# A change to a kernel

A Trainium2 kernel in Tile. Each change is traced through the code before it is run; then its result is given, and at the end why.

## The inputs

From the reference program:

~~~python
D_MODEL = 1024
BATCH = 1
SEQ = 512
DEPTH = 1
N_MOD = 6
EPS = 1e-6
GM_CHUNK = 128
GM_HEAD = 128
GM_GROUPS = D_MODEL // GM_HEAD
GM_WIDTH = GM_GROUPS * GM_HEAD
SSM_INNER = 2 * D_MODEL
SSM_HEAD_DIM = 64
SSM_HEADS = SSM_INNER // SSM_HEAD_DIM
SSM_GROUPS = 8
SSM_STATE = 128
SSM_CONV = 4
SSM_CHUNK = 128
CONV_DIM = SSM_INNER + 2 * SSM_GROUPS * SSM_STATE
D_FF = 4 * D_MODEL
IN_SIZES = (GM_WIDTH, GM_WIDTH, SSM_INNER, CONV_DIM, SSM_HEADS, D_MODEL, D_MODEL)
IN_WIDTH = sum(IN_SIZES)
kernel_name = 'hybrid_sgu_ssd_block'
_drawn_inputs = setup_inputs
def setup_inputs(seed: int = 0) -> dict:
    key = jax.random.key(seed)
    ks = jax.random.split(key, 22)
    f = jnp.float32
    L = DEPTH
    def nrm(k, shape, fan_in):
        return jax.random.normal(k, shape, f) * (fan_in ** -0.5)
    x = jax.random.normal(ks[0], (BATCH, SEQ, D_MODEL), f)
    c = jax.random.normal(ks[1], (BATCH, D_MODEL), f)
    w_mod = 0.5 * nrm(ks[2], (L, D_MODEL, N_MOD * D_MODEL), D_MODEL)
    b_mod = 0.01 * jax.random.normal(ks[3], (L, N_MOD * D_MODEL), f)
    w_in = nrm(ks[4], (L, D_MODEL, IN_WIDTH), D_MODEL)
    gm_norm_w = 1.0 + 0.05 * jax.random.normal(ks[5], (L, GM_WIDTH), f)
    gm_ws = nrm(ks[6], (L, GM_GROUPS, GM_CHUNK, GM_CHUNK), GM_CHUNK)
    gm_bs = 1.0 + 0.1 * jax.random.normal(ks[7], (L, GM_GROUPS, GM_CHUNK), f)
    conv_w = nrm(ks[8], (L, SSM_CONV, CONV_DIM), SSM_CONV)
    conv_b = 0.01 * jax.random.normal(ks[9], (L, CONV_DIM), f)
    dt0 = jnp.exp(jax.random.uniform(ks[10], (L, SSM_HEADS), f,
                                     minval=math.log(1e-3), maxval=math.log(1e-1)))
    dt_bias = dt0 + jnp.log(-jnp.expm1(-dt0))
    a_log = jnp.log(jax.random.uniform(ks[11], (L, SSM_HEADS), f, minval=1.0, maxval=16.0))
    d_skip = 1.0 + 0.1 * jax.random.normal(ks[12], (L, SSM_HEADS), f)
    ssm_norm_w = 1.0 + 0.05 * jax.random.normal(ks[13], (L, SSM_INNER), f)
    w_branch_gm = nrm(ks[14], (L, GM_WIDTH, D_MODEL), GM_WIDTH)
    w_branch_ssm = nrm(ks[15], (L, SSM_INNER, D_MODEL), SSM_INNER)
    w_out = nrm(ks[16], (L, D_MODEL, D_MODEL), D_MODEL)
    w_ff1 = nrm(ks[17], (L, D_MODEL, D_FF), D_MODEL)
    w_ff2 = nrm(ks[18], (L, D_FF, D_MODEL), D_FF)
    final_norm_w = 1.0 + 0.05 * jax.random.normal(ks[19], (D_MODEL,), f)
    return {'x': x, 'c': c, 'w_mod': w_mod, 'b_mod': b_mod, 'w_in': w_in,
            'gm_norm_w': gm_norm_w, 'gm_ws': gm_ws, 'gm_bs': gm_bs,
            'conv_w': conv_w, 'conv_b': conv_b, 'dt_bias': dt_bias, 'a_log': a_log,
            'd_skip': d_skip, 'ssm_norm_w': ssm_norm_w, 'w_branch_gm': w_branch_gm,
            'w_branch_ssm': w_branch_ssm, 'w_out': w_out, 'w_ff1': w_ff1,
            'w_ff2': w_ff2, 'final_norm_w': final_norm_w}
def setup_inputs(seed=0):
    import zlib
    import numpy as np
    out = dict(_drawn_inputs(seed))
    spreads = {}
    factors = {'b_mod': 3.513,
     'gm_norm_w': 23.216,
     'gm_bs': 4.868,
     'conv_b': 8.0,
     'd_skip': 6.935,
     'ssm_norm_w': 6.747}
    for name, (base, spread) in spreads.items():
        noise = np.random.default_rng([zlib.crc32(name.encode()), seed]).standard_normal(out[name].shape)
        drawn = base * np.exp(spread * noise) if base else spread * noise
        out[name] = jnp.asarray(drawn.astype(out[name].dtype))
    for name, factor in factors.items():
        out[name] = (out[name] * factor).astype(out[name].dtype)
    return out
~~~

## The kernel

This version passes the check below. Parts that the changes do not touch are left out, as marked.

~~~python
from contextlib import ExitStack
import concourse.bass as bass
import concourse.tile as tile
from concourse import mybir
from concourse.masks import make_identity
from concourse._compat import with_exitstack
F32 = mybir.dt.float32
F32R = mybir.dt.float32r
AF = mybir.ActivationFunctionType
ALU = mybir.AluOpType
PSUM = bass.MemoryType.PSUM
DRAM = bass.MemoryType.DRAM
P = 128
S = 512
D = 1024
NT = S // P
KB = D // P
DFF = 4096
EPS = 1e-6
NH = 32
# ... lines 21 to 33 stand in the diff
    drm = ctx.enter_context(tc.tile_pool(name="drm", bufs=1, space=DRAM))
    uid = [0]
    def nm(s):
        uid[0] += 1
        return f"{s}_{uid[0]}"
    def const(shape, name, dt=F32):
        return cst.tile(shape, dt, tag=name, name=name)
    def blk(name, dt=F32, n=512):
        return big.tile([P, n], dt, tag="b", name=nm(name), bufs=NB)
    def small(name, n):
        return big.tile([P, n], F32, tag="sm", name=nm(name), bufs=16)
    def wide(name):
        return big.tile([P, 1024], F32, tag="cr", name=nm(name), bufs=4)
    def rawt(name):
        return big.tile([P, 2048], F32, tag="raw", name=nm(name), bufs=3)
    def whl():
        H = big.tile([P, 1024], F32R, tag="wH", name=nm("wH"), bufs=4)
        L = big.tile([P, 1024], F32R, tag="wL", name=nm("wL"), bufs=4)
        return H, L
    def mm_bank():
        return psp.tile([P, 512], F32, tag="mm", name=nm("mm"), bufs=5)
    def sx_bank():
        return psp.tile([P, 512], F32, tag="sx", name=nm("sx"), bufs=3)
    def mul(o, a, b):
        dve.tensor_tensor(o, in0=a, in1=b, op=ALU.mult)
    def add(o, a, b):
        dve.tensor_tensor(o, in0=a, in1=b, op=ALU.add)
    def stt(o, a, s, b, op0, op1):
        dve.scalar_tensor_tensor(o, in0=a, scalar=s, in1=b, op0=op0, op1=op1)
    def low(L, src, H, eng=None):
        (eng or dve).tensor_tensor(L, in0=src, in1=H.bitcast(F32), op=ALU.subtract)
    def split(src, name):
        H, L = blk(name + "H", F32R), blk(name + "L", F32R)
# ... lines 67 to 85 stand in the diff
        wpos[key] = len(wreq)
# ... lines 87 to 92 stand in the diff
        for v in views:
            n = v.shape[1]
            sp.dma_start(rv[:, :, o:o + n], v.rearrange("(k p) n -> p k n", p=P))
            o += n
        Hs, Ls = [], []
# ... lines 98 to 104 stand in the diff
    def weight(key):
        i = wpos[key]
        while wnext[0] < min(len(wreq), i + 1 + AHEAD):
            emit_w(wnext[0])
            wnext[0] += 1
        Hs, Ls, h = wdone.pop(key)
        def get(k, a, b):
# ... lines 112 to 122 stand in the diff
    W = w_in[0]
    for h in range(2):
        want(("v1", h), [W[h * 512:(h + 1) * 512, OV + 512:OV + 1024]], (4, 512))
# ... lines 126 to 133 left out
    for g in range(8):
        want(("bc", g), [W[:, OB + g * P:OB + (g + 1) * P], W[:, OC + g * P:OC + (g + 1) * P]], (8, 256))
        want(("xs", g), [W[:, OX + g * 256:OX + (g + 1) * 256]], (8, 256))
        want(("z", g), [W[:, OZ + g * 256:OZ + (g + 1) * 256]], (8, 256))
# ... lines 138 to 144 stand in the diff
            want(("wo", n, h), [w_out[0][h * 512:(h + 1) * 512, n * 512:(n + 1) * 512]], (4, 512))
    for f in range(2):
        for j in range(8):
            c0 = f * 2048 + j * 256
# ... lines 149 to 151 left out
                r0 = f * 2048 + q * 512
                want(("f2", f, n, q), [w_ff2[0][r0:r0 + 512, n * 512:(n + 1) * 512]], (4, 512))
    crow = const([KB, P], "crow")
# ... lines 155 to 185 stand in the diff
    pool.affine_select(out=sel, in_=ones, compare_op=ALU.is_ge, fill=0.0, base=-(P - 1),
# ... lines 187 to 202 stand in the diff
        r2 = small("rstd", 1)
# ... lines 204 to 211 stand in the diff
            sqacc(accs[:, i:i + 1], p)
# ... lines 213 to 305 stand in the diff
        act.activation(vt[t][0], vps[t], AF.Gelu_apprx_tanh)
    uT = [None] * 8
    for j in range(3):
        uT[5 + j] = blk("u")
        act.activation(uT[5 + j], ups[j], AF.Gelu_apprx_tanh)
    vps = [mm_bank() for _ in range(NT)]
    for h in range(2):
        w = weight(("v1", h))
        for k in range(4):
            wh, wl = w(k, 0, 512)
            kk = 4 * h + k
# ... lines 317 to 320 left out
        vt[t][1] = blk("v")
# ... lines 322 to 327 left out
    later(0, v_norm)
    tick()
    cols = const([P, 96], "cols")
    wcol = const([P, P], "wcol")
# ... lines 332 to 393 stand in the diff
        later(3 + i // 2, lambda g=g: spatial(g))
    for j in range(3):
        w = weight(("u", j))
        for b in range(2):
# ... lines 398 to 402 left out
            else:
                dve.tensor_scalar(dtr, in0=ps[0:NH, :], scalar1=dtb, scalar2=None, op0=ALU.add)
            tick()
    cumd = drm.tile([NH, S], F32, name="cumd")
    ecumd = drm.tile([NH, S], F32, name="ecumd")
# ... lines 408 to 417 stand in the diff
        dve.reciprocal(q, q)
        s = blk("s")[0:NH]
        mul(s, e, q)
        mul(q, s, s)
# ... lines 422 to 432 left out
        cum = blk("cum")[0:NH]
        dve.tensor_tensor_scan(cum, keep, s, 0.0, ALU.mult, ALU.add)
        act.activation(e, cum, AF.Exp)
        sp.dma_start(cumd, cum)
        sp.dma_start(ecumd, e)
# ... lines 438 to 452 stand in the diff
            act.activation(elast, lv, AF.Exp)
        later(5, to_tok)
        later(6, lasts)
    later(1, dt_phase)
# ... lines 457 to 478 left out
        act.activation(o, ps, AF.Identity, bias=cols[:, 64 + ch:65 + ch], scale=wcol[:, 96 + ch:97 + ch])
# ... lines 480 to 484 left out
    yb = []
# ... lines 486 to 507 left out
    def ssd_group(g):
        dec, ecum = decay.pop(g)
        st_ = {}
# ... lines 511 to 524 stand in the diff
                mul(v, ps.unsqueeze(1).broadcast_to([P, 2, S]), v)
        def x_tok(b):
            h0 = 4 * g + 2 * b
# ... lines 528 to 534 stand in the diff
            pool.tensor_tensor(xw.rearrange("p (n h d) -> p n h d", n=3, h=2),
                               in0=xd[:, 0:384].rearrange("p (n h d) -> p n h d", n=3, h=2),
                               in1=wend[:, 0:3, h0:h0 + 2].unsqueeze(3).broadcast_to([P, 3, 2, 64]), op=ALU.mult)
            st_["xd", b], st_["xw", b] = xd, xw
        def states(b):
# ... lines 540 to 546 stand in the diff
            for n in (1, 2):
                for j in range(2):
                    o = n * P + j * 64
                    stt(st[:, o:o + 64], st[:, o - P:o - P + 64], elast[:, n, h0 + j:h0 + j + 1], us[:, o:o + 64],
                        ALU.mult, ALU.add)
            st_["s", b] = st
        def intra(b):
# ... lines 554 to 560 stand in the diff
            k = 2 * g + b
            stt(y, y, dcol[:, k:k + 1], ia, ALU.mult, ALU.add)
# ... lines 563 to 569 stand in the diff
            pool.tensor_tensor(y[:, P:], in0=y[:, P:], in1=e[:, P:], op=ALU.add)
            mul(y, y, st_["z", b])
            sq = st_["z", b]
            act.activation(sq, y, AF.Square)
            if b:
                pool.tensor_tensor(sq, in0=sq, in1=st_["z", 0], op=ALU.add)
                st_["q"] = split(sq, "sq")
# ... lines 577 to 584 stand in the diff
            for b in range(2):
                y = st_["x", b]
                stt(y, y, cols[:, 32 + 2 * g + b:33 + 2 * g + b], ri, ALU.mult, ALU.mult)
# ... lines 588 to 594 left out
        w = weight(("xs", g))
        for b in range(2):
            ps = mm_bank()
# ... lines 598 to 604 stand in the diff
        w = weight(("z", g))
        for b in range(2):
            ps = mm_bank()
# ... lines 608 to 621 stand in the diff
        for b in range(2):
# ... lines 623 to 643 stand in the diff
            add(gb[m], gb[m], pa[m])
            H, L = split(gb[m], "mx")
            mH.append(H)
            mL.append(L)
    x1 = [[None, None] for _ in range(NT)]
# ... lines 649 to 652 left out
        x1[t] = [xr[t][:, 0:512], xr[t][:, 512:1024]]
    def rowload(src, name):
        o = [blk(name), blk(name)]
        for n in range(2):
            sp.dma_start(o[n], src[n * 512:(n + 1) * 512].partition_broadcast(P))
# ... lines 658 to 665 stand in the diff
        add(x1[t][n], x1[t][n], q)
        sqacc(ss2[:, t, n:n + 1], x1[t][n])
    def norm2(t):
        ss = small("ss", 1)
        add(ss, ss2[:, t, 0:1], ss2[:, t, 1:2])
# ... lines 671 to 693 stand in the diff
    ws = [weight(("wo", 0, h)) for h in range(2)]
    pss = [mm_bank(), mm_bank(), mm_bank(), sx_bank()]
    for k in range(KB):
# ... lines 697 to 700 left out
    ws = [weight(("wo", 1, h)) for h in range(2)]
    xns = {}
    for t in range(NT):
# ... lines 704 to 715 stand in the diff
        mul(r, r, r)
# ... lines 717 to 736 stand in the diff
        if f == 0:
            ws = [weight(("f1", f, j)) for j in range(2)]
            pss = [mm_bank() for _ in range(4)]
# ... lines 740 to 747 stand in the diff
        for j in range(j0, 8):
            w = weight(("f1", f, j))
            for b in range(2):
                ps = mm_bank()
                projA(ps, w, b * P, h2H, h2L)
                hidden(ps)
        if f == 1:
            fnw = rowload(final_norm_w, "fnw")
# ... lines 756 to 774 stand in the diff
_INS = ['x', 'c', 'w_mod', 'b_mod', 'w_in', 'gm_norm_w', 'gm_ws', 'gm_bs', 'conv_w', 'conv_b', 'dt_bias',
        'a_log', 'd_skip', 'ssm_norm_w', 'w_branch_gm', 'w_branch_ssm', 'w_out', 'w_ff1', 'w_ff2', 'final_norm_w']
_OUTS = [((1, 512, 1024), 'float32')]
def kernel(**inputs):
# ... lines 779 to 785 left out
    for name in _INS:
        a = _np.ascontiguousarray(inputs[name])
        arrays[f"in_{name}_dram"] = a
        args.append(nc.dram_tensor(f"in_{name}_dram", a.shape, _mybir.dt.from_np(a.dtype), kind="ExternalInput").ap())
    for i, (shape, dtype) in enumerate(_OUTS):
        dt = _mybir.dt.from_np(_np.dtype(dtype))
        args.append(nc.dram_tensor(f"out_{i}_dram", shape, dt, kind="ExternalOutput").ap())
# ... lines 793 to 797 left out
~~~

## The check

Each version is built for the chip and then run in the instruction-level simulator with its race detector on. The run must end, and the outputs must be finite and agree with the reference within bounds. A version can fail by a data race, a semaphore race, a deadlock, NaN or inf, wrong values, a read of memory that it has not written, or a refusal by the build. The simulator fills memory that was never written with NaN and refuses most reads of bytes that still belong to an earlier tile. Tile gives a tile its slot at its first write; tiles of one tag take their slots in the order in which the code first writes them, while other ready work may be reordered; a deadlock over slots is found when the kernel is built.

## Change 1, to the kernel above

~~~diff
--- before.py
+++ after.py
@@ -21,13 +21,30 @@
 MASKED = -30000.0
 OU, OV, OZ, OX, OB, OC, ODT, OGA, OGB = 0, 1024, 2048, 4096, 6144, 7168, 8192, 8224, 9248
 AHEAD = 2
-NB = 59
+SPIN = 16
+POOL_L = {("v1", 0), ("v1", 1), ("u", 0), ("u", 1), ("u", 2), ("wo", 1, 0), ("wo", 1, 1), ("f1", 0, 0), ("f1", 0, 1)}
+NB = 43
 @with_exitstack
 def hybrid_block(ctx: ExitStack, tc: tile.TileContext, x, c, w_mod, b_mod, w_in, gm_norm_w, gm_ws,
                  gm_bs, conv_w, conv_b, dt_bias, a_log, d_skip, ssm_norm_w, w_branch_gm,
                  w_branch_ssm, w_out, w_ff1, w_ff2, final_norm_w, out):
     nc = tc.nc
-    pe, dve, act, pool, sp = nc.tensor, nc.vector, nc.scalar, nc.gpsimd, nc.sync
+    pool, sp = nc.gpsimd, nc.sync
+    class InOrder:
+        def __init__(self, eng, on):
+            self.eng, self.on, self.last = eng, on, None
+        def __getattr__(self, name):
+            fn = getattr(self.eng, name)
+            def call(*a, **k):
+                r = fn(*a, **k)
+                if self.on and self.last is not None:
+                    tc.add_manual_dep(r.ins, self.last.name,
+                                      mybir.DependencyInfo(mybir.DependencyClass.NoSync, mybir.DependencyReason.DATA),
+                                      reason="order")
+                self.last = r.ins
+                return r
+            return call
+    pe, dve, act = InOrder(nc.tensor, True), InOrder(nc.vector, True), InOrder(nc.scalar, True)
     cst = ctx.enter_context(tc.tile_pool(name="cst", bufs=1))
     big = ctx.enter_context(tc.tile_pool(name="big", bufs=1))
     psp = ctx.enter_context(tc.tile_pool(name="psp", bufs=1, space=PSUM))
@@ -67,19 +84,19 @@
         act.copy(H, src)
         low(L, src, H)
         return H, L
+    mm, tr = pe.matmul, pe.transpose
     pend, unit = [], [0]
     def later(n, fn):
         pend.append((unit[0] + n, fn))
-    def tick(n=1):
-        for _ in range(n):
-            unit[0] += 1
-            while True:
-                due = [e for e in pend if e[0] <= unit[0]]
-                if not due:
-                    break
-                for e in due:
-                    pend.remove(e)
-                    e[1]()
+    def tick(n=0.5):
+        unit[0] += n
+        while True:
+            due = [e for e in pend if e[0] <= unit[0]]
+            if not due:
+                break
+            for e in due:
+                pend.remove(e)
+                e[1]()
     wreq, wpos, wdone = [], {}, {}
     wnext = [0]
     def want(key, views, shape):
@@ -87,6 +104,7 @@
         wreq.append((key, views, shape))
     def emit_w(i):
         key, views, (nk, ncol) = wreq[i]
+        leng = pool if key in POOL_L else dve
         raw = rawt("raw")
         rv = raw.rearrange("p (k n) -> p k n", k=nk)
         o = 0
@@ -98,7 +116,7 @@
         for j in range(2):
             H, L = whl()
             act.copy(H, raw[:, j * 1024:(j + 1) * 1024])
-            low(L, raw[:, j * 1024:(j + 1) * 1024], H)
+            low(L, raw[:, j * 1024:(j + 1) * 1024], H, leng)
             Hs.append(H.rearrange("p (k n) -> p k n", n=ncol))
             Ls.append(L.rearrange("p (k n) -> p k n", n=ncol))
         wdone[key] = (Hs, Ls, nk // 2)
@@ -112,11 +130,13 @@
             return Hs[k // h][:, k % h, a:b], Ls[k // h][:, k % h, a:b]
         return get
     def mm3(ps, lh, ll, rh, rl, first, last):
-        pe.matmul(ps, lhsT=lh, rhs=rh, start=first, stop=False)
-        pe.matmul(ps, lhsT=lh, rhs=rl, start=False, stop=False)
-        pe.matmul(ps, lhsT=ll, rhs=rh, start=False, stop=last)
-    def projA(ps, w, col, actH, actL, nk=KB, k0=0, first=True, last=True, t0=0, t1=S):
+        mm(ps, lhsT=lh, rhs=rh, start=first, stop=False)
+        mm(ps, lhsT=lh, rhs=rl, start=False, stop=False)
+        mm(ps, lhsT=ll, rhs=rh, start=False, stop=last)
+    def projA(ps, w, col, actH, actL, nk=KB, k0=0, first=True, last=True, t0=0, t1=S, halfway=True):
         for k in range(nk):
+            if k == 4 and halfway:
+                tick()
             lh, ll = w(k, col, col + P)
             mm3(ps[:, t0:t1], lh, ll, actH[k0 + k][:, t0:t1], actL[k0 + k][:, t0:t1],
                 first and k == 0, last and k == nk - 1)
@@ -138,7 +158,7 @@
     for j in range(4):
         want(("gb", j), [W[:, OGB + j * 256:OGB + (j + 1) * 256]], (8, 256))
     for j in range(4):
-        for h in range(2):
+        for h in (1, 0):
             want(("ssm", j, h), [w_branch_ssm[0][h * D:(h + 1) * D, j * 256:(j + 1) * 256]], (8, 256))
     for n in range(2):
         for h in range(2):
@@ -155,31 +175,29 @@
     sp.dma_start(crow, c.rearrange("a (r p) -> (a r) p", p=P))
     brow = const([48, P], "brow")
     pool.dma_start(brow, b_mod[0].rearrange("(r p) -> r p", p=P))
+    def mod_load(k, halves=(0, 1), raw=None):
+        if raw is None:
+            raw = rawt("mod").rearrange("p (a k b) -> p a k b", k=8, a=2)
+        for j in halves:
+            c0 = j * D + k * P
+            sp.dma_start(raw[:, j], w_mod[0][:, c0:c0 + P].rearrange("(k p) n -> p k n", p=P))
+        return raw
+    modraw = [mod_load(0)]
     xt = []
     for t in range(NT):
         xt.append([blk("x"), blk("x")])
         for j in range(2):
             sp.dma_start(xt[t][j], x[0, t * P:(t + 1) * P, j * 512:(j + 1) * 512])
-    def mod_load(k, pieces):
-        raw = rawt("mod").rearrange("p (k a b) -> p k a b", k=8, a=2)
-        n = KB // pieces
-        for i in range(pieces):
-            for j in range(2):
-                c0 = j * D + k * P
-                sp.dma_start(raw[:, i * n:(i + 1) * n, j, :],
-                             w_mod[0][i * n * P:(i + 1) * n * P, c0:c0 + P].rearrange("(k p) n -> p k n", p=P))
-        return raw
     C0 = OU + 640
     def start_load(k):
         raw = wide("w0")
         sp.dma_start(raw[:, 0:896], W[k * P:(k + 1) * P, C0:C0 + 896])
         return raw
-    modraw = [mod_load(0, 2)]
     startraw = [start_load(0)]
+    ones = const([P, P], "ones")
+    dve.memset(ones, 1.0)
     ident = const([P, P], "ident")
     make_identity(nc, ident)
-    ones = const([P, P], "ones")
-    dve.memset(ones, 1.0)
     onesr = const([P, P], "onesr", F32R)
     dve.tensor_copy(onesr, ones)
     sel = const([P, P], "sel")
@@ -187,16 +205,10 @@
                        pattern=[[0, P]], channel_multiplier=1)
     epsc = const([P, 1], "epsc")
     dve.memset(epsc, EPS)
-    cps = sx_bank()
-    pe.transpose(out=cps[:, 0:KB], in_=crow, identity=ident[0:KB, 0:KB])
-    cact = const([P, KB], "cact")
-    act.activation(cact, cps[:, 0:KB], AF.Silu)
-    cps = sx_bank()
-    pe.transpose(out=cps[:, 16:64], in_=brow, identity=ident[0:48, 0:48])
-    bmod = const([P, 48], "bmod")
-    dve.tensor_copy(bmod, cps[:, 16:64])
-    bmod1 = const([P, 48], "bmod1")
-    dve.tensor_scalar(bmod1, in0=bmod, scalar1=1.0, scalar2=None, op0=ALU.add)
+    spinps = sx_bank()
+    def spin(n):
+        for _ in range(n):
+            mm(spinps[:, 0:P], lhsT=ones, rhs=ones, start=True, stop=True)
     def rstd_of(ss, n):
         r = small("rstd", 1)
         act.activation(r, ss, AF.Sqrt, bias=epsc, scale=1.0 / n)
@@ -204,8 +216,7 @@
         dve.reciprocal(r2, r)
         return r2
     def sqacc(dst, p):
-        j = blk("junk")
-        act.activation(j, p, AF.Square, accum_out=dst)
+        act.activation(blk("junk")[:, 0:p.shape[1]], p, AF.Square, accum_out=dst)
     def sumsq(parts):
         accs = small("acc", len(parts))
         for i, p in enumerate(parts):
@@ -213,93 +224,177 @@
         ss = small("ss", 1)
         add(ss, accs[:, 0:1], accs[:, 1:2])
         return ss
-    tps = [mm_bank() for _ in range(5)] + [sx_bank() for _ in range(3)]
+    spin(5)
+    cps = sx_bank()
+    tr(out=cps[:, 0:KB], in_=crow, identity=ident[0:KB, 0:KB])
+    cact = const([P, KB], "cact")
+    act.activation(cact, cps[:, 0:KB], AF.Silu)
+    act.activation(small("r", 1), epsc, AF.Sqrt)
+    spin(4)
+    tr(out=cps[:, 16:64], in_=brow, identity=ident[0:48, 0:48])
+    bmod, bmod1 = const([P, 48], "bmod"), const([P, 48], "bmod1")
+    dve.tensor_copy(bmod, cps[:, 16:64])
+    dve.tensor_scalar(bmod1, in0=bmod, scalar1=1.0, scalar2=None, op0=ALU.add)
+    spin(SPIN)
+    accs_ = {}
+    def mod_acc(k, j0=0, j1=KB):
+        raw = modraw[k]
+        if j0 == 0:
+            accs_[k] = [blk("acc")[:, 0:256] for _ in range(2)]
+        for j in range(j0, j1):
+            a = accs_[k][j % 2].rearrange("p (a b) -> p a b", a=2)
+            if j < 2:
+                dve.tensor_scalar(a, in0=raw[:, :, j, :], scalar1=cact[:, j:j + 1], scalar2=None, op0=ALU.mult)
+            else:
+                stt(a, raw[:, :, j, :], cact[:, j:j + 1], a, ALU.mult, ALU.add)
+        if j1 == KB:
+            add(accs_[k][0], accs_[k][0], accs_[k][1])
+    def mod_cols(k, mps):
+        acc = accs_[k][0]
+        for a in range(2):
+            mm(mps[:, a:a + 1], lhsT=acc[:, a * P:(a + 1) * P], rhs=ones[:, 0:1], start=True, stop=True)
+    def mod_add(k, mps):
+        shc, scc = small("shc", 1), small("scc", 1)
+        add(scc, mps[:, 1:2], bmod1[:, 8 + k:9 + k])
+        add(shc, mps[:, 0:1], bmod[:, k:k + 1])
+        return shc, scc
+    def wide_pair(name):
+        pair = [big.tile([P, KB, S], F32R, tag=f"hh{i}", name=nm(name), bufs=1) for i in range(2)]
+        return pair, [pair[0][:, k, :] for k in range(KB)], [pair[1][:, k, :] for k in range(KB)]
+    _, hH, hL = wide_pair("h")
+    wstart = {}
+    def start_H(k):
+        wstart[k] = whl()
+        act.copy(wstart[k][0][:, 0:896], startraw[k][:, 0:896])
+    def start_L(k):
+        H, L = wstart[k]
+        return pool.tensor_tensor(L[:, 0:896], in0=startraw[k][:, 0:896], in1=H[:, 0:896].bitcast(F32),
+                                  op=ALU.subtract).ins
+    def xn_t(ps, k, t):
+        tr(out=ps[:, t * P:(t + 1) * P], in_=xt[t][k // 4][:, (k % 4) * P:(k % 4 + 1) * P], identity=ident)
+    mps0 = sx_bank()
+    tps = [mm_bank(), mm_bank()]
+    xnT = [None] + [blk("xnT") for _ in range(KB - 1)]
+    accx = [small("acc", 2) for _ in range(NT)]
+    ssx = [small("ss", 1) for _ in range(NT)]
+    sqx = [small("sq", 1) for _ in range(NT)]
+    rs = [small("rstd", 1) for _ in range(NT)]
+    def xsq(t, j):
+        sqacc(accx[t][:, j:j + 1], xt[t][j])
+    def xsum(t):
+        add(ssx[t], accx[t][:, 0:1], accx[t][:, 1:2])
+    def xsqrt(t):
+        act.activation(sqx[t], ssx[t], AF.Sqrt, bias=epsc, scale=1.0 / D)
+    def xn(t):
+        dve.reciprocal(rs[t], sqx[t])
+        dve.tensor_scalar(xt[t][0], in0=xt[t][0], scalar1=rs[t], scalar2=None, op0=ALU.mult)
+        for k in range(2):
+            xn_t(tps[k], k, t)
+    xsq(0, 0)
+    xsq(0, 1)
+    mod_acc(0, 0, 5)
+    xsum(0)
+    xsqrt(0)
+    xsq(1, 0)
+    xsq(1, 1)
+    mod_acc(0, 5, KB)
+    xsum(1)
+    xn(0)
+    mod_cols(0, mps0)
+    xsq(2, 0)
+    xsqrt(1)
+    xsq(2, 1)
+    xn(1)
+    spin(3)
+    xsum(2)
+    xsq(3, 0)
+    xsqrt(2)
+    xsq(3, 1)
+    xn(2)
+    mc = mod_add(0, mps0)
+    spin(3)
+    xsum(3)
+    xsqrt(3)
+    start_H(0)
+    start_L(0)
+    xn(3)
+    spin(3)
+    def mod_H(k, xk):
+        act.activation(hH[k], xk, AF.Identity, bias=mc[0], scale=mc[1])
+    def mod_f(k, xk):
+        hf = blk("h")
+        dve.tensor_scalar(hf, in0=xk, scalar1=mc[1], scalar2=mc[0], op0=ALU.mult, op1=ALU.add)
+        return hf
+    mod_H(0, tps[0])
+    hf = mod_f(0, tps[0])
+    dve.tensor_copy(xnT[1], tps[1])
+    low(hL[0], hf, hH[0])
+    for k in range(1, KB):
+        modraw.append(mod_load(k))
+        startraw.append(start_load(k))
     for t in range(NT):
-        r = rstd_of(sumsq(xt[t]), D)
-        for j in range(2):
-            dve.tensor_scalar(xt[t][j], in0=xt[t][j], scalar1=r, scalar2=None, op0=ALU.mult)
-        for k in range(KB):
-            pe.transpose(out=tps[k][:, t * P:(t + 1) * P], in_=xt[t][k // 4][:, (k % 4) * P:(k % 4 + 1) * P],
-                         identity=ident)
-    xnT = []
-    for k in range(KB):
-        xnT.append(blk("xnT"))
-        if k % 2:
-            act.copy(xnT[k], tps[k])
-        else:
-            dve.tensor_copy(xnT[k], tps[k])
-    hH, hL = [], []
+        act.mul(xt[t][1], xt[t][1], rs[t])
+    mod_acc(1)
+    start_H(1)
+    start_L(1)
     vps = [mm_bank() for _ in range(NT)]
     ups = [mm_bank(), sx_bank(), sx_bank()]
-    wstart = {}
-    def start_split(k):
-        raw = startraw[k]
-        H, L = whl()
-        act.copy(H[:, 0:896], raw[:, 0:896])
-        low(L[:, 0:896], raw[:, 0:896], H[:, 0:896], pool)
-        wstart[k] = (H, L)
-    accs_ = {}
-    def mod_acc(k):
-        raw = modraw[k]
-        acc = blk("acc")[:, 0:256]
-        accv = acc.rearrange("p (a b) -> p a b", a=2)
-        dve.tensor_scalar(accv, in0=raw[:, 0], scalar1=cact[:, 0:1], scalar2=None, op0=ALU.mult)
-        for j in range(1, KB):
-            stt(accv, raw[:, j], cact[:, j:j + 1], accv, ALU.mult, ALU.add)
-        accs_[k] = acc
-    def mod_h(k):
-        acc = accs_.pop(k)
-        mps = sx_bank()
-        for j in range(2):
-            pe.matmul(mps[:, j:j + 1], lhsT=acc[:, j * P:(j + 1) * P], rhs=ones[:, 0:1], start=True, stop=True)
-        shc, scc = small("shc", 1), small("scc", 1)
-        add(shc, mps[:, 0:1], bmod[:, k:k + 1])
-        add(scc, mps[:, 1:2], bmod1[:, 8 + k:9 + k])
-        hf, H, L = blk("h"), blk("hH", F32R), blk("hL", F32R)
-        dve.tensor_scalar(hf, in0=xnT[k], scalar1=scc, scalar2=shc, op0=ALU.mult, op1=ALU.add)
-        act.activation(H, xnT[k], AF.Identity, bias=shc, scale=scc)
-        low(L, hf, H)
-        hH.append(H)
-        hL.append(L)
-    start_split(0)
-    mod_acc(0)
-    mod_h(0)
     for k in range(KB):
-        if k + 1 < KB:
-            modraw.append(mod_load(k + 1, 1))
-            startraw.append(start_load(k + 1))
-            start_split(k + 1)
-            mod_acc(k + 1)
         WH, WL = wstart[k]
         H, L = hH[k], hL[k]
-        for t in range(NT):
-            if t == 2 and k + 1 < KB:
-                mod_h(k + 1)
-            mm3(vps[t], H[:, t * P:(t + 1) * P], L[:, t * P:(t + 1) * P], WH[:, 384:896], WL[:, 384:896],
-                k == 0, k == KB - 1)
-        for j, ps in enumerate(ups):
-            mm3(ps, WH[:, j * P:(j + 1) * P], WL[:, j * P:(j + 1) * P], H, L, k == 0, k == KB - 1)
-    r1 = const([P, P], "r1")
-    pool.memset(r1, 0.0)
-    pool.dma_start(r1[0:8], gm_norm_w[0].rearrange("(r p) -> r p", p=P))
-    pool.dma_start(r1[32:48], ssm_norm_w[0].rearrange("(r p) -> r p", p=P))
-    pool.dma_start(r1[64:96], conv_b[0].rearrange("(r p) -> r p", p=P))
-    r2 = const([P, P], "r2")
-    pool.dma_start(r2, conv_w[0].rearrange("t (b p) -> (t b) p", p=P))
-    dtb = const([NH, 1], "dtb")
-    pool.dma_start(dtb, dt_bias.rearrange("l h -> h l"))
-    nega = const([NH, 1], "nega")
-    pool.dma_start(nega, a_log.rearrange("l h -> h l"))
-    dcol = const([P, 16], "dcol")
-    for j in range(2):
-        pool.dma_start(dcol[j * 64:(j + 1) * 64, :],
-                       d_skip[0].rearrange("(b j) -> j b", j=2)[j].partition_broadcast(64))
-    bsb = [blk("bsb"), blk("bsb")]
-    for j in range(2):
-        pool.dma_start(bsb[j].rearrange("p (g i) -> p g i", i=P),
-                       gm_bs[0][4 * j:4 * j + 4].partition_broadcast(P))
-    wsr = wide("wsr")
-    pool.dma_start(wsr.rearrange("p (g j) -> p g j", j=P), gm_ws[0].rearrange("g i j -> i g j"))
+        banks = [(vps[t], t) for t in range(NT)] + [(ps, 4 + j) for j, ps in enumerate(ups)]
+        steps = [(i, b) for i in range(3) for b in banks] if k < KB - 1 else [(i, b) for b in banks for i in range(3)]
+        for n, (i, (ps, b)) in enumerate(steps):
+            w, h = (WL if i == 2 else WH), (L if i == 1 else H)
+            if b < 4:
+                lhsT, rhs = h[:, b * P:(b + 1) * P], w[:, 384:896]
+            else:
+                lhsT, rhs = w[:, (b - 4) * P:(b - 3) * P], h
+            mm(ps, lhsT=lhsT, rhs=rhs, start=k == 0 and i == 0, stop=k == KB - 1 and i == 2)
+            if n == 6 and k + 2 < KB:
+                tp = sx_bank()
+                for t in range(NT):
+                    xn_t(tp, k + 2, t)
+            if n == 12 and k + 1 < KB:
+                mps = sx_bank()
+                mod_cols(k + 1, mps)
+        if k + 2 < KB:
+            act.copy(xnT[k + 2], tp)
+        if k + 1 < KB:
+            mc = mod_add(k + 1, mps)
+            mod_H(k + 1, xnT[k + 1])
+            hf = mod_f(k + 1, xnT[k + 1])
+        if k + 2 < KB:
+            start_H(k + 2)
+            pool_at = start_L(k + 2)
+            mod_acc(k + 2, 0, 2)
+        if k + 1 < KB:
+            low(hL[k + 1], hf, hH[k + 1])
+        if k + 2 < KB:
+            mod_acc(k + 2, 2, KB)
+    dve.on = act.on = False
+    with tc.issue_after(pool_at):
+        r1 = const([P, P], "r1")
+        pool.memset(r1, 0.0)
+        pool.dma_start(r1[0:8], gm_norm_w[0].rearrange("(r p) -> r p", p=P))
+        pool.dma_start(r1[32:48], ssm_norm_w[0].rearrange("(r p) -> r p", p=P))
+        pool.dma_start(r1[64:96], conv_b[0].rearrange("(r p) -> r p", p=P))
+        r2 = const([P, P], "r2")
+        pool.dma_start(r2, conv_w[0].rearrange("t (b p) -> (t b) p", p=P))
+        dtb = const([NH, 1], "dtb")
+        pool.dma_start(dtb, dt_bias.rearrange("l h -> h l"))
+        nega = const([NH, 1], "nega")
+        pool.dma_start(nega, a_log.rearrange("l h -> h l"))
+        dcol = const([P, 16], "dcol")
+        for j in range(2):
+            pool.dma_start(dcol[j * 64:(j + 1) * 64, :],
+                           d_skip[0].rearrange("(b j) -> j b", j=2)[j].partition_broadcast(64))
+        bsb = [blk("bsb"), blk("bsb")]
+        for j in range(2):
+            pool.dma_start(bsb[j].rearrange("p (g i) -> p g i", i=P),
+                           gm_bs[0][4 * j:4 * j + 4].partition_broadcast(P))
+        wsr = wide("wsr")
+        pool.dma_start(wsr.rearrange("p (g j) -> p g j", j=P), gm_ws[0].rearrange("g i j -> i g j"))
     vt = []
     for t in range(NT):
         vt.append([blk("v"), None])
@@ -332,62 +427,64 @@
     wsT = []
     def vectors():
         cps = sx_bank()
-        pe.transpose(out=cps[:, 0:P], in_=r1, identity=ident)
-        pe.transpose(out=cps[:, P:2 * P], in_=r2, identity=ident)
+        tr(out=cps[:, 0:P], in_=r1, identity=ident)
+        tr(out=cps[:, P:2 * P], in_=r2, identity=ident)
         dve.tensor_copy(cols, cps[:, 0:96])
         dve.tensor_copy(wcol, cps[:, P:2 * P])
         for j in range(2):
             ps = sx_bank()
             for g in range(4):
-                pe.transpose(out=ps[:, g * P:(g + 1) * P], in_=wsr[:, (4 * j + g) * P:(4 * j + g + 1) * P],
+                tr(out=ps[:, g * P:(g + 1) * P], in_=wsr[:, (4 * j + g) * P:(4 * j + g + 1) * P],
                              identity=ident)
             wsT.append(blk("wsT"))
             dve.tensor_copy(wsT[j], ps)
     w3 = wsr.rearrange("p (g j) -> p g j", j=P)
     pool.affine_select(out=w3, in_=w3, compare_op=ALU.is_ge, fill=0.0, base=0, pattern=[[0, 8], [-1, P]],
                        channel_multiplier=1)
-    grow = drm.tile([2, D], F32, name="grow")
-    sh2c, sc2c = const([P, KB], "sh2c"), const([P, KB], "sc2c")
+    grow = drm.tile([4, D], F32, name="grow")
+    def small_row(name):
+        return blk(name)[0:1, :]
     def mod2(q):
         which, half = divmod(q, 2)
-        which = which + 2
-        c0 = which * D + half * 512
-        acc = blk("acc")
+        c0 = (2 + which) * D + half * 512
+        acc = [blk("acc"), blk("acc")]
         for j2 in range(2):
             raw = rawt("mod2").rearrange("p (k n) -> p k n", k=4)
             sp.dma_start(raw, w_mod[0][j2 * 512:(j2 + 1) * 512, c0:c0 + 512].rearrange("(k p) n -> p k n", p=P))
             for j in range(4):
                 kk = j2 * 4 + j
-                if kk == 0:
-                    dve.tensor_scalar(acc, in0=raw[:, 0], scalar1=cact[:, 0:1], scalar2=None, op0=ALU.mult)
+                a = acc[j % 2]
+                if kk < 2:
+                    dve.tensor_scalar(a, in0=raw[:, j], scalar1=cact[:, kk:kk + 1], scalar2=None, op0=ALU.mult)
                 else:
-                    stt(acc, raw[:, j], cact[:, kk:kk + 1], acc, ALU.mult, ALU.add)
+                    stt(a, raw[:, j], cact[:, kk:kk + 1], a, ALU.mult, ALU.add)
+        pool.tensor_tensor(acc[0], in0=acc[0], in1=acc[1], op=ALU.add)
+        br = small_row("br")
+        sp.dma_start(br, b_mod[0:1, c0:c0 + 512])
         def finish():
+            H, L = split(acc[0], "m2")
+            later(2.5, lambda: rows(H, L))
+        def rows(H, L):
             ps = sx_bank()
-            for j in range(4):
-                pe.matmul(ps[:, j:j + 1], lhsT=acc[:, j * P:(j + 1) * P], rhs=ones[:, 0:1], start=True, stop=True)
-            b = (bmod1 if which == 4 else bmod)[:, which * 8 + half * 4:which * 8 + half * 4 + 4]
-            if which in (3, 4):
-                dst = sh2c if which == 3 else sc2c
-                add(dst[:, half * 4:half * 4 + 4], ps[:, 0:4], b)
-            else:
-                gc = small("gc", 4)
-                add(gc, ps[:, 0:4], b)
-                r = 0 if which == 2 else 1
-                sp.dma_start(grow[r, half * 512:(half + 1) * 512].rearrange("(j p) -> p j", p=P), gc)
-        later(2, finish)
+            mm(ps, lhsT=onesr, rhs=H, start=True, stop=False)
+            mm(ps, lhsT=onesr, rhs=L, start=False, stop=True)
+            stt(br, ps[0:1, :], 1.0 if which == 2 else 0.0, br, ALU.add, ALU.add)
+            sp.dma_start(grow[which:which + 1, half * 512:(half + 1) * 512], br)
+        later(3, finish)
     yaH, yaL = [None] * 8, [None] * 8
     def spatial(g):
         ps = sx_bank()
         for n in range(NT):
-            pe.matmul(ps[:, n * P:(n + 1) * P], lhsT=vt[n][g // 4][:, (g % 4) * P:(g % 4 + 1) * P],
+            mm(ps[:, n * P:(n + 1) * P], lhsT=vt[n][g // 4][:, (g % 4) * P:(g % 4 + 1) * P],
                       rhs=wsT[g // 4][:, (g % 4) * P:(g % 4 + 1) * P], start=True, stop=True)
         y = blk("ya")
         bs = bsb[g // 4][:, (g % 4) * P:(g % 4 + 1) * P].unsqueeze(1).broadcast_to([P, NT, P])
         stt(y.rearrange("p (n i) -> p n i", i=P), ps.rearrange("p (n i) -> p n i", i=P), cols[:, g:g + 1],
             bs, ALU.mult, ALU.add)
         mul(y, y, uT[g])
-        yaH[g], yaL[g] = split(y, "ya")
+        yaH[g], yaL[g] = blk("yaH", F32R), blk("yaL", F32R)
+        act.copy(yaH[g], y)
+        low(yaL[g], y, yaH[g], pool)
     dtr = const([NH, S], "dtr")
     later(2, vectors)
     for i, g in enumerate((5, 6, 7, 0, 1, 2, 3, 4)):
@@ -408,10 +505,11 @@
     cumt, dtt = const([P, NT, NH], "cumt"), const([P, NT, NH], "dtt")
     wend, elast = const([P, NT, NH], "wend"), const([P, NT, NH], "elast")
     def dt_phase():
-        act.activation(nega, nega, AF.Exp)
+        e = blk("e")[0:NH]
+        ab = act.activation(e, dtr, AF.Abs).ins
+        with tc.issue_after(ab):
+            act.activation(nega, nega, AF.Exp)
         dve.tensor_scalar(nega, in0=nega, scalar1=-1.0, scalar2=None, op0=ALU.mult)
-        e = blk("e")[0:NH]
-        act.activation(e, dtr, AF.Abs)
         act.activation(e, e, AF.Exp, scale=-1.0)
         q = blk("q")[0:NH]
         dve.tensor_scalar(q, in0=e, scalar1=2.0, scalar2=None, op0=ALU.add)
@@ -438,15 +536,15 @@
         def to_tok():
             ps = sx_bank()
             for n in range(NT):
-                pe.transpose(out=ps[:, n * NH:(n + 1) * NH], in_=cum[:, n * P:(n + 1) * P],
+                tr(out=ps[:, n * NH:(n + 1) * NH], in_=cum[:, n * P:(n + 1) * P],
                              identity=ident[0:NH, 0:NH])
-                pe.transpose(out=ps[:, P + n * NH:P + (n + 1) * NH], in_=dt[:, n * P:(n + 1) * P],
+                tr(out=ps[:, P + n * NH:P + (n + 1) * NH], in_=dt[:, n * P:(n + 1) * P],
                              identity=ident[0:NH, 0:NH])
             dve.tensor_copy(cumt, ps[:, 0:P].rearrange("p (n h) -> p n h", h=NH))
             dve.tensor_copy(dtt, ps[:, P:2 * P].rearrange("p (n h) -> p n h", h=NH))
         def lasts():
             lps = sx_bank()
-            pe.matmul(lps[:, 0:P], lhsT=sel, rhs=cumt.rearrange("p n h -> p (n h)"), start=True, stop=True)
+            mm(lps[:, 0:P], lhsT=sel, rhs=cumt.rearrange("p n h -> p (n h)"), start=True, stop=True)
             lv = lps[:, 0:P].rearrange("p (n h) -> p n h", h=NH)
             dve.tensor_tensor(wend, in0=lv, in1=cumt, op=ALU.subtract)
             act.activation(wend, wend, AF.Exp)
@@ -511,14 +609,14 @@
         def b_tok():
             ps = sx_bank()
             for n in range(3):
-                pe.transpose(out=ps[:, n * P:(n + 1) * P], in_=st_["B"][:, n * P:(n + 1) * P], identity=ident)
+                tr(out=ps[:, n * P:(n + 1) * P], in_=st_["B"][:, n * P:(n + 1) * P], identity=ident)
             st_["bt"] = blk("btok")[:, 0:384]
             act.copy(st_["bt"], ps[:, 0:384])
         def scores():
             BT, CT = st_["B"], st_["C"]
             ps = sx_bank()
             for n in range(NT):
-                pe.matmul(ps[:, n * P:(n + 1) * P], lhsT=BT[:, n * P:(n + 1) * P], rhs=CT[:, n * P:(n + 1) * P],
+                mm(ps[:, n * P:(n + 1) * P], lhsT=BT[:, n * P:(n + 1) * P], rhs=CT[:, n * P:(n + 1) * P],
                           start=True, stop=True)
             for b in range(2):
                 v = dec[b].rearrange("p (h i) -> p h i", h=2)
@@ -528,7 +626,7 @@
             xs = st_["x", b]
             tp = sx_bank()
             for n in range(NT):
-                pe.transpose(out=tp[:, n * P:(n + 1) * P], in_=xs[:, n * P:(n + 1) * P], identity=ident)
+                tr(out=tp[:, n * P:(n + 1) * P], in_=xs[:, n * P:(n + 1) * P], identity=ident)
             xd, xw = blk("xd"), blk("xw")[:, 0:384]
             mul(xd.rearrange("p (n h d) -> p n h d", n=NT, h=2), tp.rearrange("p (n h d) -> p n h d", n=NT, h=2),
                 dtt[:, :, h0:h0 + 2].unsqueeze(3).broadcast_to([P, NT, 2, 64]))
@@ -540,7 +638,7 @@
             h0 = 4 * g + 2 * b
             us = sx_bank()
             for n in range(3):
-                pe.matmul(us[:, n * P:(n + 1) * P], lhsT=st_["bt"][:, n * P:(n + 1) * P],
+                mm(us[:, n * P:(n + 1) * P], lhsT=st_["bt"][:, n * P:(n + 1) * P],
                           rhs=st_["xw", b][:, n * P:(n + 1) * P], start=True, stop=True)
             st = blk("st")[:, 0:384]
             dve.tensor_copy(st[:, 0:P], us[:, 0:P])
@@ -554,7 +652,7 @@
             ia = sx_bank()
             for n in range(NT):
                 for j in range(2):
-                    pe.matmul(ia[j * 64:(j + 1) * 64, n * P:(n + 1) * P],
+                    mm(ia[j * 64:(j + 1) * 64, n * P:(n + 1) * P],
                               lhsT=st_["xd", b][:, n * P + j * 64:n * P + (j + 1) * 64],
                               rhs=dec[b][:, j * S + n * P:j * S + (n + 1) * P], start=True, stop=True)
             y = st_["x", b]
@@ -563,7 +661,7 @@
         def inter(b):
             it = sx_bank()
             for n in range(1, NT):
-                pe.matmul(it[:, n * P:(n + 1) * P], lhsT=st_["s", b][:, (n - 1) * P:n * P],
+                mm(it[:, n * P:(n + 1) * P], lhsT=st_["s", b][:, (n - 1) * P:n * P],
                           rhs=st_["C"][:, n * P:(n + 1) * P], start=True, stop=True)
             y, e = st_["x", b], ecum[b]
             mul(e[:, P:], it[:, P:], e[:, P:])
@@ -577,8 +675,8 @@
         def norm():
             H, L = st_["q"]
             ps = sx_bank()
-            pe.matmul(ps, lhsT=onesr, rhs=H, start=True, stop=False)
-            pe.matmul(ps, lhsT=onesr, rhs=L, start=False, stop=True)
+            mm(ps, lhsT=onesr, rhs=H, start=True, stop=False)
+            mm(ps, lhsT=onesr, rhs=L, start=False, stop=True)
             ri = st_["z", 0]
             act.activation(ri, ps, AF.Sqrt, bias=epsc, scale=1.0 / 256)
             dve.reciprocal(ri, ri)
@@ -598,7 +696,7 @@
             projA(ps, w, b * P, hH, hL)
             st_["x", b] = conv(ps, 2 * g + b)
             later(1, [b_tok, scores][b])
-            later(2, lambda b=b: x_tok(b))
+            later(2.5, lambda b=b: x_tok(b))
             tick()
         if g + 1 < 8:
             decays(g + 1)
@@ -608,14 +706,21 @@
             projA(ps, w, b * P, hH, hL)
             st_["z", b] = blk("zs")
             act.activation(st_["z", b], ps, AF.Silu)
-            later(2, lambda b=b: states(b))
-            later(2, lambda b=b: intra(b))
-            later(3, lambda b=b: inter(b))
+            later(2.5, lambda b=b: states(b))
+            later(3, lambda b=b: intra(b))
+            later(4, lambda b=b: inter(b))
             tick()
-        later(5, norm)
+        later(5.5, norm)
     decays(0)
     for g in range(8):
         ssd_group(g)
+    ybH, ybL = [None] * 16, [None] * 16
+    def yb_split(i):
+        ybH[i], ybL[i] = split(yb[i], "yb")
+    for i in range(4):
+        later(1.5 + i, lambda i=i: yb_split(8 + i))
+    for i in range(4):
+        later(5.5 + i / 2, lambda i=i: yb_split(12 + i))
     gb = []
     for j in range(4):
         w = weight(("gb", j))
@@ -623,21 +728,23 @@
             ps = mm_bank()
             projA(ps, w, b * P, hH, hL)
             gb.append(blk("gb"))
-            act.activation(gb[-1], ps, AF.Sigmoid)
+            sig = act.activation(gb[-1], ps, AF.Sigmoid).ins
             tick()
     assert not pend
-    ybH, ybL = [], []
-    for i in range(16):
-        H, L = split(yb[i], "yb")
-        ybH.append(H)
-        ybL.append(L)
+    with tc.issue_after(sig):
+        act.activation(small("r", 1), epsc, AF.Sqrt)
+    _, y0H, y0L = wide_pair("y")
+    for i in range(8):
+        act.copy(y0H[i], yb[i])
+        low(y0L[i], yb[i], y0H[i])
+    ybH[0:8], ybL[0:8] = y0H, y0L
     mH, mL = [], []
     for j in range(4):
         pss = [mm_bank(), mm_bank()]
-        for h in range(2):
+        for h in (1, 0):
             w = weight(("ssm", j, h))
             for b in range(2):
-                projA(pss[b], w, b * P, ybH, ybL, k0=8 * h, first=h == 0, last=h == 1)
+                projA(pss[b], w, b * P, ybH, ybL, k0=8 * h, first=h == 1, last=h == 0)
         for b in range(2):
             m = 2 * j + b
             mul(gb[m], pss[b], gb[m])
@@ -658,8 +765,8 @@
         return o
     g1row = rowload(grow[0], "g1")
     ss2 = const([P, NT, 2], "ss2")
-    h2H = [blk("h2H", F32R) for _ in range(KB)]
-    h2L = [blk("h2L", F32R) for _ in range(KB)]
+    sh2row, sc2row = rowload(grow[1], "sh2"), rowload(grow[2], "sc2")
+    (h2Hw, h2Lw), h2H, h2L = wide_pair("h2")
     def resid1(t, n, ps):
         q = blk("r1")
         mul(q, ps, g1row[n])
@@ -671,23 +778,19 @@
         r = rstd_of(ss, D)
         xn = [blk("xn2"), blk("xn2")]
         for n in range(2):
-            dve.tensor_scalar(xn[n], in0=x1[t][n], scalar1=r, scalar2=None, op0=ALU.mult)
+            stt(xn[n], x1[t][n], r, sc2row[n], ALU.mult, ALU.mult)
+            (dve if n else pool).tensor_tensor(xn[n], in0=xn[n], in1=sh2row[n], op=ALU.add)
         return xn
     def to_h2(t, xn):
         tsl = slice(t * P, (t + 1) * P)
         for n in range(2):
             ps = sx_bank()
             for j in range(4):
-                pe.transpose(out=ps[:, j * P:(j + 1) * P], in_=xn[n][:, j * P:(j + 1) * P], identity=ident)
-            h2 = blk("h2")
-            for j in range(4):
-                k = 4 * n + j
-                jsl = slice(j * P, (j + 1) * P)
-                dve.tensor_scalar(h2[:, jsl], in0=ps[:, jsl], scalar1=sc2c[:, k:k + 1], scalar2=sh2c[:, k:k + 1],
-                                  op0=ALU.mult, op1=ALU.add)
-                act.activation(h2H[k][:, tsl], ps[:, jsl], AF.Identity, bias=sh2c[:, k:k + 1],
-                               scale=sc2c[:, k:k + 1])
-                low(h2L[k][:, tsl], h2[:, jsl], h2H[k][:, tsl])
+                tr(out=ps[:, j * P:(j + 1) * P], in_=xn[n][:, j * P:(j + 1) * P], identity=ident)
+            o = (slice(None), slice(4 * n, 4 * n + 4), tsl)
+            pv = ps.rearrange("p (k i) -> p k i", i=P)
+            act.copy(h2Hw[o], pv)
+            dve.tensor_tensor(h2Lw[o], in0=pv, in1=h2Hw[o].bitcast(F32), op=ALU.subtract)
     def wo_mm(ps, ws, k, t):
         wh, wl = ws[k // 4](k % 4, 0, 512)
         mm3(ps, mH[k][:, t * P:(t + 1) * P], mL[k][:, t * P:(t + 1) * P], wh, wl, k == 0, k == KB - 1)
@@ -704,12 +807,12 @@
         ps = mm_bank()
         for k in range(KB):
             wo_mm(ps, ws, k, t)
+            if k == 1 and t > 1:
+                to_h2(t - 2, xns[t - 2])
         resid1(t, 1, ps)
         xns[t] = norm2(t)
-        if t:
-            to_h2(t - 1, xns[t - 1])
-    g2row = rowload(grow[1], "g2")
-    fss = const([P, NT, 2], "fss")
+    g2row = rowload(grow[3], "g2")
+    fss = const([P, NT, 3], "fss")
     def hidden(ps):
         r = blk("r")
         act.activation(r, ps, AF.Relu)
@@ -717,20 +820,28 @@
         H, L = split(r, "a")
         aH.append(H)
         aL.append(L)
-    def resid2(t, n, ps, last):
-        q = blk("r2")
-        mul(q, ps, g2row[n])
-        add(x1[t][n], x1[t][n], q)
+    xf = [[None, None] for _ in range(NT)]
+    def resid2(t, n, ps, last, c0=0, c1=512):
+        q = blk("r2")[:, c0:c1]
+        xs = x1[t][n][:, c0:c1]
+        mul(q, ps[:, c0:c1], g2row[n][:, c0:c1])
+        add(xs, xs, q)
         if last:
-            sqacc(fss[:, t, n:n + 1], x1[t][n])
-    def finish(t):
+            i = n + (c0 > 0)
+            sqacc(fss[:, t, i:i + 1], xs)
+            if c0 == 0:
+                xf[t][n] = blk("xf")
+            mul(xf[t][n][:, c0:c1], xs, fnw[n][:, c0:c1])
+    def finish(t, parts):
         ss = small("ss", 1)
         add(ss, fss[:, t, 0:1], fss[:, t, 1:2])
+        if parts > 2:
+            add(ss, ss, fss[:, t, 2:3])
         r = rstd_of(ss, D)
-        for n in range(2):
-            o = blk("o")
-            stt(o, x1[t][n], r, fnw[n], ALU.mult, ALU.mult)
-            sp.dma_start(out[0, t * P:(t + 1) * P, n * 512:(n + 1) * 512], o)
+        act.mul(xf[t][0], xf[t][0], r)
+        dve.tensor_scalar(xf[t][1], in0=xf[t][1], scalar1=r, scalar2=None, op0=ALU.mult)
+        for n, q in ((1, sp), (0, act)):
+            q.dma_start(out[0, t * P:(t + 1) * P, n * 512:(n + 1) * 512], xf[t][n])
     for f in range(2):
         aH, aL = [], []
         j0 = 0
@@ -740,8 +851,8 @@
             for t0 in (0, 256):
                 for i in range(4):
                     projA(pss[i], ws[i // 2], (i % 2) * P, h2H, h2L, t0=t0, t1=t0 + 256)
-                    if t0 == 0 and i == 0:
-                        to_h2(3, xns[3])
+                    if t0 == 0 and i < 2:
+                        to_h2(2 + i, xns[2 + i])
                     if t0:
                         hidden(pss[i])
             j0 = 2
@@ -756,19 +867,25 @@
         for n in range(2):
             pss = [mm_bank() for _ in range(NT)] if n == 0 else [mm_bank()] + [sx_bank() for _ in range(3)]
             lastn = f == 1 and n == 1
+            if lastn:
+                pss.append(mm_bank())
             for qp in range(2):
                 ws = [weight(("f2", f, n, 2 * qp)), weight(("f2", f, n, 2 * qp + 1))]
                 tail = lastn and qp == 1
-                order = [(k, t) for t in range(NT) for k in range(8)] if tail else \
-                    [(k, t) for k in range(8) for t in range(NT)]
-                for k, t in order:
-                    wh, wl = ws[k // 4](k % 4, 0, 512)
+                parts = [(t, t, 0, 512) for t in range(NT)]
+                if lastn:
+                    parts = parts[:3] + [(3, 3, 0, 256), (3, 4, 256, 512)]
+                steps = [(k, p) for p in parts for k in range(8)] if tail else \
+                    [(k, p) for k in range(8) for p in parts]
+                for k, (t, i, c0, c1) in steps:
+                    wh, wl = ws[k // 4](k % 4, c0, c1)
                     kk = 8 * qp + k
-                    mm3(pss[t], aH[kk][:, t * P:(t + 1) * P], aL[kk][:, t * P:(t + 1) * P], wh, wl,
+                    mm3(pss[i][:, c0:c1], aH[kk][:, t * P:(t + 1) * P], aL[kk][:, t * P:(t + 1) * P], wh, wl,
                         kk == 0, kk == 15)
                     if tail and k == 7:
-                        resid2(t, n, pss[t], True)
-                        finish(t)
+                        resid2(t, n, pss[i], True, c0, c1)
+                        if c1 == 512:
+                            finish(t, 2 if c0 == 0 else 3)
             if not lastn:
                 for t in range(NT):
                     resid2(t, n, pss[t], f == 1)
~~~

### Trace

1. Diff by hunk.
 - Constants: `NB` 59→43 for tag `b`; `SPIN`, `POOL_L`; `InOrder` wrapper on PE, DVE and ACT.
 - `tick` steps 0.5, with a halfway tick in `projA`; `emit_w` sends some `L` splits to Pool.
 - `ssm` weights in order (1, 0), in the request and in the use.
 - Startup rewritten: raw layout `(a k b)`, `spin` on an `sx` bank, two-chain `mod_acc`, staged `xn`, tags `hh0`/`hh1` with bufs=1.
 - `issue_after` blocks; `grow` grows to 4 rows; `mod2` now makes rows by a ones-matmul; `yaL` on Pool.
 - `later` delays changed; `yb` split partly under the gate loop, partly in `hh`.
 - `norm2`/`to_h2` use rows; `resid2`/`finish` use `xf`, `fss` [P,4,3], a fifth bank for t=3.

2. Space. 59 slots of 2 KiB are 118 KiB. Now 43 slots are 86 KiB, plus `hh0` and `hh1` at 8·512·4 = 16 KiB each: 86+32 = 118 KiB. `sh2c`, `sc2c` (32 bytes each) go and `fss` grows by 16 bytes. The total does not grow.

3. `InOrder`. Each call adds `tc.add_manual_dep(r.ins, self.last.name, ...)` as NoSync. `(eng or dve)` tests an object with no `__bool__` on its class, so it is true. `dve.on = act.on = False` stops edges for DVE and ACT; PE stays in code order. Data waits are still Tile's, so no semaphore is hand-made. The question becomes whether code order itself can cycle.

4. `sx` banks at startup, 3 slots. First writes run `spinps`, `cps`, `mps0`, `ups[1]`, `ups[2]`, then `tp`, `mps` in turn. Both `ups` stay to the end, so `tp` and `mps` share one slot. For k=0, `tp` is written after n=6, and `mps` at n=12 must wait for `act.copy(xnT[2], tp)`, which comes later in the text. Can PE then wait for ever? ACT has `start_H(1)` and the `act.mul`s before that copy, none needing a matmul past n=6. At k=3 ACT's predecessors are `mod_H(3)` and `start_H(4)`; the latter needs the `wH` slot of `wstart[0]`, read by k=0 only. At k=6 no `tp` exists. The next `tp` waits for `mod_add`, which depends on matmuls already issued. No cycle.

5. `mm` banks, 5 slots. `tps` holds two; `vps[3]` and `ups[0]` need them back. Their readers, `mod_H(0, tps[0])`, `mod_f(0, tps[0])` and `dve.tensor_copy(xnT[1], tps[1])`, depend on `mod_add(0, mps0)` and the transposes, all before the first `vps` matmul on PE. Closed.

6. Cross-engine order before the loop. ACT `xsqrt(0)` needs DVE `xsum(0)`, behind `mod_acc(0, 0, 5)`, which needs `cact` from ACT's earlier `Silu`. DVE `xn(0)` needs `xsqrt(0)`; PE `mod_cols(0)` follows the transposes of `xn(0)`; `mod_add(0)` follows `xn(2)` on DVE. Every arrow points back in the text.

7. Startup values. `raw[:, j]` receives [P,8,128] for shift (j=0) and scale (j=1); `raw[:, :, j, :]` is [P,2,128], matching the `(a b)` view. Chains j=0 and j=1 initialise, 2..7 add, and `j1 == KB` joins them. `mps[:, 1:2]` plus `bmod1[:, 8+k]` is the scale. `xn` scales only `xt[t][0]`; are blocks 4..7 transposed unscaled? `act.mul(xt[t][1], xt[t][1], rs[t])` stands before the loop, and `xn_t(tp, k + 2, t)` first reads half 1 at k=2. The multiplier there is a [P,1] operand; the Trainium skill lets ACTIVATE's scale be a per-partition pointer (ScalarE: Activation LUTs), though how the builder's `mul` takes it is not printed.

8. Main loop products. Cases i=0,1,2 give WH·H, WH·L, WL·H, with 21 steps. Bank start is at k=0, i=0; stop at k=7, i=2, with the last k bank by bank. Each accumulation has its own 2 KiB bank, and `tp`/`mps` another, so no start flag clears a live group, per the Trainium skill's PSUM page. `hL[k+1]` is written in iteration k, before i=1 of k+1 reads it.

9. `hh` reuse with one buffer. `h` is last read by the gate projections; `act.copy(y0H[i], yb[i])` follows them. `y` is last read by `ssm` h=0; `h2Hw[o]` is first written in the `wo` n=1 loop. Each new owner needs only earlier PE work.

10. Timing of `later`. Each `projA` plus `tick()` moves 1 unit. With u0 after the first xs projection: `b_tok` at u0+1, `scores` u0+2, `x_tok` 2.5 and 3.5, `states` 4.5 and 5.5, `intra` 5 and 6, `inter` 6 and 7, `norm` u0+9. Producers precede users. After group 7 the gate loop gives 8 units; `norm` lands at 5.5, the splits of `yb[14]`, `yb[15]` at 6.5 and 7. `assert not pend` holds for these; calls to `mod2` are in left-out lines, needing 5.5 units.

11. Tag `b` capacity. Gate loop end: 8 `pa`, 8 `gb`, 8 unsplit `yb`, 16 halves = 40 of 43. In the groups, about 24 lasting tiles late on, plus roughly 4 from the previous group and 8 of this one: near 40. Conv and decay temporaries are left out, so this is close but not shown over. Feed-forward: 32 `aH`/`aL` + 2 `g2` + 2 `fnw` + 4 `xf` = 40, then `r2` and `junk`, at most 42. Does `xf[t][1]` in the tail overflow? The tail reads only `aH`/`aL` 8..15; 0..7 had their last read at qp=0, freeing 16 first. Closed.

12. `mod2` rows. `which` 0..3 are gate1, shift2, scale2, gate2; `1.0 if which == 2` adds the one to scale; readers take `grow[0..3]` in that meaning. `stt(br, ps[0:1, :], ...)` has one PSUM input, legal on VectorE. `pool.tensor_tensor(acc[0]...)` touches SBUF only.

13. `h2`. `to_h2(0)` and `to_h2(1)` run at t=2 and 3; `to_h2(2)`, `to_h2(3)` inside t0=0, i=0 and 1, which reads tokens 0..255 only. Tokens 256..511 are read afterwards. `pv` is [P,4,128], as is `h2Hw[o]`.

14. Tail. t=3 uses `pss[3][:, 0:256]` and `pss[4][:, 256:512]`, separate banks with their own start. `fss` indices 1 and 2 are filled, and `finish(3, 3)` adds index 2. For t<3 only indices 0 and 1 are read, so the unwritten index 2 is never touched. `ssm`: `first=h == 1, last=h == 0` agrees with (1, 0).

15. Weighing. No certain fault was found. The riskiest access is the shared `tp`/`mps` slot under forced PE order, closed by `act.copy(xnT[k + 2], tp)` being ahead of `mod_H(k + 1, ...)` on ACT. What remains is the tight count of tag `b`, whose failure would be a slot deadlock. The forecast is a pass.

Verdict before the run: it passes the check (chance of passing: 82 in 100).

### Result

The version passed the check.

## Why change 1 passed

A near version deadlocked:

~~~text
DeadlockException: Deadlock detected!
Tile sx_83_323 (needed by I-324, InstMatmult from kernel.py::39) is waiting for a slot of tag 'sx' of pool 'psp' (bufs=3); all of that tag's slots are held by sx_80_303, sx_81_304, sx_82_312.
Tile mod_65_264 (needed by I-265, InstDMACopy from kernel.py::183) is waiting for a slot of tag 'raw' of pool 'big' (bufs=3); all of that tag's slots are held by mod_59_249, mod_61_254, mod_63_259.
Tile w0_68_272 (needed by I-273, InstDMACopy from kernel.py::194) is waiting for a slot of tag 'cr' of pool 'big' (bufs=4); all of that tag's slots are held by w0_60_252, w0_62_257, w0_64_262, w0_66_267.
[cut]
~~~

From that version to this one:

~~~diff
--- before.py
+++ after.py
@@ -359,4 +359,6 @@
                 mps = sx_bank()
                 mod_cols(k + 1, mps)
+        if k + 2 < KB:
+            act.copy(xnT[k + 2], tp)
         if k + 1 < KB:
             mc = mod_add(k + 1, mps)
@@ -364,5 +366,4 @@
             hf = mod_f(k + 1, xnT[k + 1])
         if k + 2 < KB:
-            act.copy(xnT[k + 2], tp)
             start_H(k + 2)
             pool_at = start_L(k + 2)
~~~

The easiest place to break was the third `sx` slot. `sx` has `bufs=3`, and `ups[1]` and `ups[2]` hold two slots to the end of the main loop, so `tp` and `mps` must share the last one. `mps` gets it only after `tp` is read by `act.copy(xnT[k + 2], tp)`. `InOrder` makes ACT follow code order, so everything before that copy on ACT must run without `mps`.

In this version the copy stands before `mod_H(k + 1, ...)`. The ACT work ahead of it needs no later matmul, so the slot is freed, `mod_cols` writes `mps`, and `mod_add` and `mod_H` follow.

The near version places the copy after `mod_H`. There the cycle is: `mps` waits for `tp`'s slot, which waits for the copy, which the ACT edge puts after `mod_H(k + 1, ...)`, which needs `mc` from `mod_add(k + 1, mps)`.

Its message fits: `sx_83_323`, needed by a matmul, likely `mps`, waits on `sx_80_303` and `sx_81_304` (likely `ups[1]`, `ups[2]`) and `sx_82_312` (likely `tp`). The waiting `raw` and `cr` tiles are likely follow-on: `mod_acc` and `start_H` stand behind the same stuck instructions. The rule comes from the code's bank count and `InOrder` edges; the message confirms it.

The trace in hindsight. The forecast was right. Step 4 decided it: it found that `tp` and `mps` share one slot and that no ACT work before the copy needs a matmul past n=6; step 15 named the same copy standing ahead of `mod_H`. Its numbers recount: 3 slots less 2 for `ups`, and no `tp` from k=6 on. Three places rested on left-out lines or a guess: how the builder's `mul` takes a [P,1] operand (step 7), the `mod2` calls (step 10), and the temporaries of conv and decay in the estimate near 40 of 43 (step 11). The pass settles these for the build and the simulator; a chip run is not run.

To carry over. When a change forces an engine into code order, check for each pair of tiles sharing a pool slot that the read which frees the slot stands, on its engine, before any instruction that needs the next tile in that slot.
